# A change to a kernel

A Trainium2 kernel in raw Bass. Each change is traced through the code before it is run; then its result is given, and at the end why.

## The inputs

From the reference program:

~~~python
D_MODEL = 1024
BATCH = 1
SEQ = 1024
DEPTH = 1
N_MEM = 256
HEAD_DIM = 64
MIX_WIDTH = D_MODEL
NSA_HEADS = (MIX_WIDTH // 2) // HEAD_DIM
NSA_KV_GROUPS = 2
NSA_HPG = NSA_HEADS // NSA_KV_GROUPS
NSA_WIDTH = NSA_HEADS * HEAD_DIM
NSA_KV_WIDTH = NSA_KV_GROUPS * HEAD_DIM
CMP_BLOCK = 32
CMP_STRIDE = 16
CMP_HIDDEN = 2 * HEAD_DIM
SEL_BLOCK = 64
SEL_TOPK = 8
WINDOW = 512
Q_BLOCK = 128
RET_HEADS = (MIX_WIDTH - NSA_WIDTH) // HEAD_DIM
RET_WIDTH = RET_HEADS * HEAD_DIM
RET_CHUNK = 128
ROPE_BASE = 10000.0
PROJ_WIDTH = NSA_WIDTH + 6 * NSA_KV_WIDTH + 3 * NSA_HEADS + 4 * RET_WIDTH
PROJ_SPLIT_POINTS = (NSA_WIDTH, NSA_WIDTH + 6 * NSA_KV_WIDTH,
                     NSA_WIDTH + 6 * NSA_KV_WIDTH + 3 * NSA_HEADS)
MEM_HEADS = 4
MEM_WIDTH = MEM_HEADS * HEAD_DIM
N_GROUPS = 4
EXPERTS_PER_GROUP = 8
N_EXPERTS = N_GROUPS * EXPERTS_PER_GROUP
TOP_K_IN_GROUP = 2
EXPERT_FF = D_MODEL // 4
MOE_BLOCK = 128
EPS = 1e-6
NEG_INF = -1e30
FORCE_SCORE = 1e9
~~~

The reference program's inputs, by name, type and shape:

~~~text
x: float32 [1, 1024, 1024]
mem: float32 [1, 256, 1024]
mix_norm: float32 [1, 1024]
w_in: float32 [1, 1024, 3352]
nsa_q_norm: float32 [1, 64]
nsa_kcmp_norm: float32 [1, 64]
nsa_ksel_norm: float32 [1, 64]
nsa_kwin_norm: float32 [1, 64]
cmp_pos_k: float32 [1, 32, 64]
cmp_pos_v: float32 [1, 32, 64]
cmp_k_w1: float32 [1, 2048, 128]
cmp_k_w2: float32 [1, 128, 64]
cmp_v_w1: float32 [1, 2048, 128]
cmp_v_w2: float32 [1, 128, 64]
nsa_out_norm: float32 [1, 512]
ret_out_norm: float32 [1, 512]
w_out: float32 [1, 1024, 1024]
mem_x_norm: float32 [1, 1024]
mem_kv_norm: float32 [1, 1024]
mem_wq: float32 [1, 1024, 256]
mem_wkv: float32 [1, 1024, 512]
mem_q_norm: float32 [1, 64]
mem_k_norm: float32 [1, 64]
mem_wo: float32 [1, 256, 1024]
ffn_norm: float32 [1, 1024]
router_group_w: float32 [1, 1024, 4]
router_group_b: float32 [1, 4]
router_expert_w: float32 [1, 4, 1024, 8]
router_expert_b: float32 [1, 4, 8]
exp_w_gate: float32 [1, 32, 1024, 256]
exp_w_up: float32 [1, 32, 1024, 256]
exp_w_down: float32 [1, 32, 256, 1024]
~~~

## The kernel

This version passes the check below. Parts that the changes do not touch are left out, as marked.

~~~python
from contextlib import ExitStack
import numpy as np
import concourse.bass as bass
from concourse import mybir
F32 = mybir.dt.float32
BF16 = mybir.dt.bfloat16
I32 = mybir.dt.int32
ALU = mybir.AluOpType
ACT = mybir.ActivationFunctionType
AX = mybir.AxisListType
P = 128
D = 1024
S = 1024
# ... lines 14 to 36 left out
RQ, RK, RV, Q, KV1, KV2, RG = range(7)
# ... lines 38 to 54 left out
        self.eng.wait_ge(self.sem, self.base + self.n)
class Memory:
    def __init__(self):
        self.taken = []
def phase_semaphores(nc, m):
    def take(name):
        m.taken.append(nc.alloc_semaphore(name=name))
        return m.taken[-1]
    return take
def bc(ap, shape):
    return ap.to_broadcast(shape)
def heads(ap, n=NH):
    return ap.rearrange("p (h d) -> p h d", h=n)
def phase_project(nc, m, io):
    with ExitStack() as st:
        sem = phase_semaphores(nc, m)
        sb = lambda n, s, d=F32: st.enter_context(nc.sbuf_tensor(n, s, d))
        ps = lambda n: st.enter_context(nc.psum_tensor(n, [P, 512], F32))
        x = sb("x", [P, D])
        grow = sb("grow", [P, D])
        xs = sb("xs", [P, D])
        xT = sb("xT", [P, KT, P])
        rope = sb("rope", [P, 4, 256])
        raw = sb("raw", [P, 7, 512])
        rq, rk, t1, t2 = [sb(n, [P, 512]) for n in "rq rk t1 t2".split()]
        yc, qn = t2, rq
        rqT = sb("rqT", [P, 4, P])
        rkT = sb("rkT", [P, 4, P])
        inT = sb("inT", [P, NH, P])
        qT = sb("qT", [P, 512])
        kd = sb("kd", [P, 2, NG, 2, HD])
        state = sb("state", [P, 4, P])
        gret = sb("gret", [P, 512])
        sg = sb("sg", [P, 512])
        ssx = sb("ssx", [P, 1])
        stat = sb("stat", [P, 16])
        pw = sb("pw", [P, 16])
        ystat = sb("ystat", [P, 16])
        ypw = sb("ypw", [P, 8])
        tp = [ps("tp0"), ps("tp1")]
        pj = [ps("pj0"), ps("pj1")]
        inn = [ps("in0"), ps("in1")]
        yp, sp_ = ps("yp"), ps("stp")
        s = {n: sem("p_" + n) for n in (
            "const_in gret_in x_in rope_in sq xs turned evac proj raw roped inner masked outer ready2 upd y "
            "ms rs qn yms yrs sig qout out oout chain qgain").split()}
        w_in_sem = [sem(f"w_in{c}") for c in range(7)]
        w, at = {}, 0
        for c in (RV, Q, KV1, KV2, RG, RQ, RK):
            n = CHUNKS[c][1]
            w[c] = m.arena[:, at:at + KT * n].rearrange("p (k n) -> p k n", k=KT)
            at += KT * n
        NCH = 21
        xv = io["x"].rearrange("(t p) d -> t p d", p=P)
        rv = io["rope"].rearrange("(t p) n -> t p n", p=P)
        ocv = m.oc_d.rearrange("(t p) d -> t p d", p=P)
        def tiles(eng, body):
            with eng.Fori(0, NT - 1) as i:
                body(i, False)
            body(NT - 1, True)
        with nc.Block() as block:
            @block.sync
            def _(sp):
                sp.dma_start(x[:], xv[0]).then_inc(s["x_in"], 16)
                sp.dma_start(grow[:], io["g_mix"]).then_inc(s["const_in"], 16)
                sp.dma_start(m.early[:], io["early"]).then_inc(s["const_in"], 16)
                sp.dma_start(m.gcol[:], io["gcol"]).then_inc(s["const_in"], 16)
                for c in range(7):
                    at, n = CHUNKS[c]
                    sp.dma_start(w[c], io["w_in"].rearrange("(k p) n -> p k n", p=P)[:, :, at:at + n]
                                 ).then_inc(w_in_sem[c], 16)
                    if c == 0:
                        sp.dma_start(rope[:].rearrange("p a b -> p (a b)"), rv[0]).then_inc(s["rope_in"], 16)
                sp.dma_start(gret[:], io["g_out"][:, 512:1024]).then_inc(s["gret_in"], 16)
                for a in range(2):
                    sp.dma_start(m.w2[:, a, :], (io["cmp_k_w2"], io["cmp_v_w2"])[a]).then_inc(m.w2_in, 16)
                sp.dma_start(m.pos[:].rearrange("p a b -> p (a b)"), io["cmp_pos"]).then_inc(m.w2_in, 16)
                def body(i, last):
                    if not last:
                        sp.wait_ge(s["xs"], i + 1)
# ... lines 135 to 141 stand in the diff
                with sp.Fori(0, NT - 1) as i:
                    body(i, False)
                sp.wait_ge(s["proj"], 7 * (NT - 1) + RQ + 1)
                for a, w1 in enumerate((io["cmp_k_w1"], io["cmp_v_w1"])):
                    sp.dma_start(m.w1[:, a, :].rearrange("q (p n) -> q p n", p=CB // 2),
                                 w1.rearrange("(p q) n -> q p n", q=P)).then_inc(m.w1_in[a], 16)
                body(NT - 1, True)
                sp.wait_ge(s["qout"], 16 * NT)
                sp.wait_ge(s["oout"], 16 * NT)
            @block.scalar
            def _(act):
                squares = raw[:, Q:Q + 2, :].rearrange("p a b -> p (a b)")
                def square(i):
                    act.wait_ge(s["x_in"], 16 * i + 16)
                    nc.scalar.activation(squares, x[:], ACT.Square, accum_out=ssx[:]).then_inc(s["sq"], 1)
                def turn_x(u):
# ... lines 158 to 164 stand in the diff
                    n = CHUNKS[c][1]
                    src = inn[0] if c == RG else pj[c % 2]
                    nc.scalar.activation(raw[:, c, 0:n], src[:, 0:n], ACT.Copy).then_inc(s["raw"], 1)
                def body(i, last):
                    u = 2 + 7 * i
                    evac(i, RQ)
                    if not last:
                        square(i + 1)
                    evac(i, RK)
                    for n, dst in enumerate((rqT, rkT)):
                        act.wait_ge(s["turned"], u + n + 1)
                        nc.scalar.activation(dst[:], tp[n][:].rearrange("p (k q) -> p k q", k=4),
                                             ACT.Copy).then_inc(s["evac"], 1)
# ... lines 178 to 187 stand in the diff
                    act.wait_ge(s["qout"], 16 * i)
                    nc.scalar.activation(qT[:], tp[0][:], ACT.Copy, scale=m.qgain[:]).then_inc(s["evac"], 1)
                    act.wait_ge(s["turned"], u + 4)
                    nc.scalar.activation(m.kcvcT[:, :, bass.ts(i, P)],
                                         tp[1][:, 0:256].rearrange("p (a q) -> p a q", a=2), ACT.Copy)
                    nc.scalar.activation(m.ksT[:, :, bass.ts(i, P)],
                                         tp[1][:, 256:512].rearrange("p (a q) -> p a q", a=2), ACT.Copy,
                                         scale=m.gcol[:, 1:2]).then_inc(s["evac"], 1)
                    act.wait_ge(s["turned"], u + 5)
# ... lines 197 to 204 stand in the diff
                tiles(act, body)
            @block.gpsimd
            def _(pool):
                def body(i, last):
                    pool.wait_ge(s["raw"], 7 * i + 6)
                    nc.gpsimd.tensor_copy(m.vs[:, bass.ts(i, P)], raw[:, KV1, 384:512])
                    nc.gpsimd.tensor_copy(m.vw[:, bass.ts(i, P)], raw[:, KV2, 128:256])
                    pool.wait_ge(s["ms"], i + 2)
                    nc.gpsimd.tensor_tensor(pw[:], stat[:], m.mhalf[:, 0:16], ALU.pow).then_inc(s["rs"], 1)
                    pool.wait_ge(s["yms"], i + 1)
                    nc.gpsimd.tensor_tensor(ypw[:], ystat[:, 0:8], m.mhalf[:, 0:8], ALU.pow).then_inc(s["yrs"], 1)
                pool.wait_ge(s["ms"], 1)
                nc.gpsimd.tensor_tensor(pw[:, 12:13], stat[:, 12:13], m.mhalf[:, 0:1], ALU.pow).then_inc(s["rs"], 1)
                tiles(pool, body)
            @block.vector
            def _(dve):
                def rotate(done, src, dst, cos, sin, last_sem):
                    v = src.rearrange("p (h a d) -> p h a d", h=NH, a=2)
                    o = dst[:].rearrange("p (h a d) -> p h a d", h=NH, a=2)
                    a = t1[:].rearrange("p (h a d) -> p h a d", h=NH, a=2)
                    b = t2[:].rearrange("p (h a d) -> p h a d", h=NH, a=2)
                    c = rope[:, cos, :].rearrange("p (h o d) -> p h o d", h=NH, o=1)
                    sn = rope[:, sin, :].rearrange("p (h o d) -> p h o d", h=NH, o=1)
                    done(nc.vector.tensor_tensor(a, v, bc(c, [P, NH, 2, 32]), ALU.mult))
                    done(nc.vector.tensor_tensor(b, v, bc(sn, [P, NH, 2, 32]), ALU.mult))
                    done(nc.vector.tensor_tensor(o[:, :, 0], a[:, :, 0], b[:, :, 1], ALU.subtract))
                    nc.vector.tensor_tensor(o[:, :, 1], b[:, :, 0], a[:, :, 1], ALU.add).then_inc(last_sem, 1)
                def norm_x(i):
                    nc.vector.scalar_tensor_tensor(xs[:], x[:], pw[:, 12:13], grow[:], ALU.mult,
                                                   ALU.mult).then_inc(s["xs"], 1)
                    dve.wait_ge(s["xs"], i + 1)
                def body(i, last):
                    done = Chain(dve, s["chain"], 4 + NCH * i)
                    dve.wait_ge(s["rope_in"], 16 * i + 16)
                    dve.wait_ge(s["raw"], 7 * i + 1)
                    rotate(done, raw[:, RQ, :], rq, 0, 1, s["roped"])
                    dve.wait_ge(s["roped"], 2 * i + 1)
                    dve.wait_ge(s["raw"], 7 * i + 2)
                    rotate(done, raw[:, RK, :], rk, 2, 3, s["roped"])
                    dve.wait_ge(s["roped"], 2 * i + 2)
                    for h in range(2):
                        dve.wait_ge(s["inner"], 2 * i + h + 1)
                        nc.vector.tensor_tensor(inT[:].rearrange("p (a b) q -> p b a q", b=2)[:, h],
                                                inn[h][:].rearrange("p (a q) -> p a q", a=4),
                                                bc(m.c("tri").unsqueeze(1), [P, 4, P]), ALU.mult).then_inc(s["masked"], 1)
                        dve.wait_ge(s["masked"], 2 * i + h + 1)
                    dve.wait_ge(s["raw"], 7 * i + 6)
                    done(nc.vector.tensor_tensor(t1[:], raw[:, Q, :], raw[:, Q, :], ALU.mult))
                    done(nc.vector.tensor_reduce(stat[:, 0:8], heads(t1[:]), AX.X, ALU.add))
                    done(nc.vector.tensor_tensor(t1[:, 0:128], raw[:, KV1, 256:384], raw[:, KV1, 256:384], ALU.mult))
                    done(nc.vector.tensor_tensor(t1[:, 128:256], raw[:, KV2, 0:128], raw[:, KV2, 0:128], ALU.mult))
                    done(nc.vector.tensor_reduce(stat[:, 8:12], heads(t1[:, 0:256], 4), AX.X, ALU.add))
                    if last:
                        nc.vector.tensor_scalar(stat[:, 0:12], stat[:, 0:12], 1.0 / HD, EPS, ALU.mult,
                                                ALU.add).then_inc(s["ms"], 1)
                    else:
                        done(nc.vector.tensor_scalar(stat[:, 0:12], stat[:, 0:12], 1.0 / HD, EPS, ALU.mult, ALU.add))
                        dve.wait_ge(s["sq"], i + 2)
                        nc.vector.tensor_scalar(stat[:, 12:13], ssx[:], 1.0 / D, EPS, ALU.mult,
                                                ALU.add).then_inc(s["ms"], 1)
                    dve.wait_ge(s["rs"], i + 2)
                    nc.vector.tensor_tensor(heads(qn[:]), heads(raw[:, Q, :]),
                                            bc(pw[:, 0:8].unsqueeze(2), [P, NH, HD]), ALU.mult).then_inc(s["qn"], 1)
                    for b, (c, at) in enumerate(((KV1, 256), (KV2, 0))):
                        for dup in range(2):
                            nc.vector.tensor_tensor(kd[:, b, :, dup, :], heads(raw[:, c, at:at + 128], 2),
# ... lines 271 to 284 stand in the diff
                                                 bc(ystat[:, 8:16].unsqueeze(2), [P, NH, HD]), ALU.subtract))
                    done(nc.vector.tensor_tensor(t1[:], yc[:], yc[:], ALU.mult))
                    done(nc.vector.tensor_reduce(ystat[:, 0:8], heads(t1[:]), AX.X, ALU.add))
                    nc.vector.tensor_scalar(ystat[:, 0:8], ystat[:, 0:8], 1.0 / HD, EPS, ALU.mult,
                                            ALU.add).then_inc(s["yms"], 1)
                    dve.wait_ge(s["sig"], i + 1)
                    done(nc.vector.tensor_tensor(t1[:], raw[:, RG, :], sg[:], ALU.mult))
                    dve.wait_ge(s["gret_in"], 16)
                    done(nc.vector.tensor_tensor(t1[:], t1[:], gret[:], ALU.mult))
                    dve.wait_ge(s["yrs"], i + 1)
                    done(nc.vector.tensor_tensor(heads(yc[:]), heads(yc[:]), bc(ypw[:].unsqueeze(2), [P, NH, HD]),
                                                 ALU.mult))
                    nc.vector.tensor_tensor(sg[:], yc[:], t1[:], ALU.mult).then_inc(s["out"], 1)
                    dve.wait_ge(s["out"], i + 1)
                    if not last:
                        assert done.n == NCH, done.n
                done = Chain(dve, s["chain"])
                done(nc.vector.memset(m.mhalf[:], -0.5))
                done(nc.vector.memset(stat[:], 1.0))
                done(nc.vector.memset(pw[:], 1.0))
                nc.vector.memset(state[:], 0.0).then_inc(s["ready2"], 1)
                dve.wait_ge(s["sq"], 1)
                nc.vector.tensor_scalar(stat[:, 12:13], ssx[:], 1.0 / D, EPS, ALU.mult, ALU.add).then_inc(s["ms"], 1)
                dve.wait_ge(s["rs"], 1)
                dve.wait_ge(s["const_in"], 48)
                norm_x(0)
                done(nc.vector.tensor_scalar(m.qgain[:], m.gcol[:, 0:1], HD ** -0.5, None, ALU.mult))
                nc.vector.tensor_scalar(m.mqgain[:], m.gcol[:, 3:4], HD ** -0.5, None, ALU.mult).then_inc(s["qgain"], 1)
                tiles(dve, body)
            @block.tensor
            def _(pe):
                def turn(bank, pieces):
# ... lines 317 to 333 stand in the diff
                    for k in range(KT):
                        last = nc.tensor.matmul(dst[:, 0:n], xT[:, k, :], w[c][:, k, :],
                                                start=k == 0, stop=k == KT - 1)
                    last.then_inc(s["proj"], 1)
                def body(i, last_tile):
                    u = 2 + 7 * i
# ... lines 340 to 345 stand in the diff
                    turn(1, [rk[:, k * P:(k + 1) * P] for k in range(4)])
                    project(i, Q)
                    pe.wait_ge(s["evac"], u + 2)
                    for h in [0, 2, 4, 6, 1, 3, 5, 7]:
                        r = slice(HD * (h % 2), HD * (h % 2) + HD)
                        last = nc.tensor.matmul(inn[h % 2][:, (h // 2) * P:(h // 2 + 1) * P], rkT[r, h // 2, :],
                                                rqT[r, h // 2, :], start=True, stop=True)
                        if h >= 6:
                            last.then_inc(s["inner"], 1)
                    pe.wait_ge(s["raw"], 7 * i + 3)
                    for a in range(4):
                        last = nc.tensor.matmul(sp_[:, a * P:(a + 1) * P], rk[:, a * P:(a + 1) * P],
# ... lines 358 to 364 stand in the diff
                                         stop=False)
                        for h in (2 * a, 2 * a + 1):
# ... lines 367 to 386 stand in the diff
    with ExitStack() as st:
        sem = phase_semaphores(nc, m)
        sb = lambda n, s, d=F32: st.enter_context(nc.sbuf_tensor(n, s, d))
        ps = lambda n: st.enter_context(nc.psum_tensor(n, [P, 512], F32))
        w2, pos = m.w2, m.pos
        blk = sb("cblk", [P, CB // 2, NG, NC])
        sg = sb("csg", [P, 2 * NCR])
        hid = sb("chid", [P, 2, 2 * NCR])
        kc = sb("ckc", [NC, NG, HD])
        kn = sb("ckn", [NC, NG, 2, HD])
        stat = sb("cstat", [NC, 2])
        pw = sb("cpw", [NC, 2])
        spare = m.arena[:, 2 * m.slot_size:]
        wkv = spare[:, 0:KT * 512].rearrange("p (k n) -> p k n", k=KT)
        mem = spare[:, KT * 512:KT * 512 + T * D].rearrange("p (t d) -> p t d", t=T)
        hT = sb("memT", [P, KT, NMEM])
        squares = hT[:, 0:4, :].rearrange("p k q -> p (k q)")
        kv = sb("memkv", [P, T, 512])
        mkn = sb("memkn", [P, T, 256])
        mstat = sb("memstat", [P, 4 * T])
        mpw = sb("mempw", [P, 4 * T])
        gmem = sb("gmem", [P, D])
        hp = [ps(f"chp{a}") for a in range(2)]
        op, ctp = ps("cop"), ps("ctp")
        tp = [ps("mtp0"), ps("mtp1")]
        pj = [ps("mpj0"), ps("mpj1")]
        s = {n: sem("k_" + n) for n in (
            "late_in blk hid sig act out ms rs kn cturned chain wkv_in mem_in ssq mms mrs normed turned evac "
            "projected kraw kready cleared").split()}
        with nc.Block() as block:
            @block.sync
            def _(sp):
                sp.dma_start(mem, io["mem"].rearrange("(t p) d -> p t d", p=P)).then_inc(s["mem_in"], 16)
                sp.dma_start(gmem[:], io["g_memkv"]).then_inc(s["mem_in"], 16)
                sp.dma_start(wkv, io["mem_wkv"].rearrange("(k p) n -> p k n", p=P)).then_inc(s["wkv_in"], 16)
                sp.dma_start(m.middle[:], io["middle"]).then_inc(s["late_in"], 16)
                sp.dma_start(m.gout[:], io["g_out"][:, 0:512]).then_inc(s["late_in"], 16)
                for e in range(2):
                    load_expert(sp, m, io, e, e)
            @block.scalar
            def _(act):
                def gates(a):
                    act.wait_ge(s["hid"], a + 1)
                    if a:
                        act.wait_ge(s["act"], 1)
                    nc.scalar.activation(sg[:].rearrange("p (g c) -> p g c", g=NG),
                                         hp[a][:, 0:NG * NC].rearrange("p (g c) -> p g c", g=NG)[:, :, 0:NCR],
                                         ACT.Sigmoid).then_inc(s["sig"], 1)
                act.wait_ge(s["mem_in"], 32)
                for t in range(T):
                    nc.scalar.activation(squares, mem[:, t], ACT.Square, accum_out=mstat[:, t:t + 1]).then_inc(s["ssq"], 1)
                    act.wait_ge(s["ssq"], t + 1)
                gates(0)
                for n in range(4):
                    act.wait_ge(s["turned"], n + 1)
                    t, h = divmod(n, 2)
                    nc.scalar.activation(hT[:, 4 * h:4 * h + 4, t * P:(t + 1) * P],
                                         tp[n % 2][:].rearrange("p (k q) -> p k q", k=4), ACT.Copy).then_inc(s["evac"], 1)
                for t in range(T):
                    act.wait_ge(s["projected"], t + 1)
                    nc.scalar.activation(kv[:, t], pj[t][:], ACT.Copy).then_inc(s["kraw"], 1)
                gates(1)
                act.wait_ge(s["cleared"], 1)
                for t in range(T):
                    act.wait_ge(s["turned"], 4 + t + 1)
                    for half in range(2):
                        r = slice(HD * half, HD * half + HD)
                        nc.scalar.activation(m.kmT[r, :, half, t * P:(t + 1) * P],
                                             tp[t % 2][r, 0:256].rearrange("p (k q) -> p k q", k=2), ACT.Copy,
                                             scale=m.gcol[r, 4:5])
                act.wait_ge(s["cturned"], 1)
                for half in range(2):
                    r = slice(HD * half, HD * half + HD)
                    nc.scalar.activation(m.kcT[r, :, half, 0:NCR],
                                         ctp[r, 0:2 * NCR].rearrange("p (g c) -> p g c", g=NG),
                                         ACT.Copy, scale=m.gcol[r, 5:6])
            @block.gpsimd
            def _(pool):
                pool.wait_ge(s["mms"], 1)
                nc.gpsimd.tensor_tensor(mpw[:, 0:T], mstat[:, T:2 * T], m.mhalf[:, 0:T], ALU.pow).then_inc(s["mrs"], 1)
# ... lines 467 to 540 left out
            def _(pe):
# ... lines 542 to 550 left out
                for n in range(4):
                    t, h = divmod(n, 2)
                    pe.wait_ge(s["normed"], t + 1)
                    if n >= 2:
                        pe.wait_ge(s["evac"], n - 1)
                    for k in range(4):
                        last = nc.tensor.transpose(tp[n % 2][:, k * P:(k + 1) * P],
# ... lines 558 to 560 left out
                pe.wait_ge(s["evac"], 4)
# ... lines 562 to 568 left out
                for t in range(T):
                    for k in range(2):
                        last = nc.tensor.transpose(tp[t][:, k * P:(k + 1) * P], mkn[:, t, k * P:(k + 1) * P],
# ... lines 572 to 589 left out
def phase_select(nc, m, io):
    with ExitStack() as st:
        sem = phase_semaphores(nc, m)
        sb = lambda n, s, d=F32: st.enter_context(nc.sbuf_tensor(n, s, d))
        ps = lambda n: st.enter_context(nc.psum_tensor(n, [P, 512], F32))
# ... lines 595 to 602 left out
        tp = [ps("stp0"), ps("stp1")]
        oc = [ps("soc0"), ps("soc1")]
        im, nt = ps("simp_"), ps("snt")
        s = {n: sem("s_" + n) for n in (
            "q_in scored shifted expd probs turned evac outed taken imped impt notsel nturned nevac chain cleared").split()}
# ... lines 608 to 610 left out
        with nc.Block() as block:
# ... lines 612 to 619 left out
            def _(pe):
# ... lines 621 to 628 left out
                def outputs(i):
                    pe.wait_ge(s["probs"], i + 1)
                    if i >= 2:
                        pe.wait_ge(s["evac"], i - 1)
                    for k in range(4):
                        last = nc.tensor.transpose(tp[i % 2][:, k * P:(k + 1) * P], sc[i % 2][:, k * P:(k + 1) * P],
                                                   m.c("ident"))
                    last.then_inc(s["turned"], 1)
                    pe.wait_ge(s["evac"], i + 1)
# ... lines 638 to 668 left out
            def _(act):
# ... lines 670 to 678 left out
                for i in range(NT):
# ... lines 680 to 684 left out
                    nc.scalar.activation(pT[i % 2][:], tp[i % 2][:].rearrange("p (k q) -> p k q", k=4),
                                         ACT.Copy).then_inc(s["evac"], 1)
# ... lines 687 to 744 left out
def phase_attend(nc, m, io):
    units = list(attention_units())
    with ExitStack() as st:
# ... lines 748 to 758 left out
        tp = [st.enter_context(nc.psum_tensor(f"atp{b}", [P, 512], F32)) for b in range(2)]
# ... lines 760 to 770 left out
        with nc.Block() as block:
# ... lines 772 to 794 left out
            def _(pe):
# ... lines 796 to 822 left out
                def turn(u):
                    pe.wait_ge(s["expd"], u + 1)
                    for j, (k, n) in enumerate(pieces[u]):
                        f = first_piece[u] + j
                        if f >= 2:
                            pe.wait_ge((s["evac0"], s["evac1"])[f % 2], f // 2)
                        for b in range(n):
                            last = nc.tensor.transpose(tp[f % 2][:, b * P:(b + 1) * P],
                                                       probs[u % 2][:, (k + b) * P:(k + b + 1) * P], m.c("ident"))
                        last.then_inc(s["turned"], 1)
# ... lines 833 to 846 left out
                for u in range(U + 3):
                    if u < U:
                        scores(u)
                    if 2 <= u < U + 2:
                        turn(u - 2)
                    if u >= 3:
                        values(u - 3)
            def evacuate(eng, copy, u, parity, sem_):
                for j, (k, n) in enumerate(pieces[u]):
                    f = first_piece[u] + j
                    if f % 2 == parity:
# ... lines 858 to 860 left out
                        copy(pT[u % 2][:, k:k + n, :],
                             tp[f % 2][:, 0:n * P].rearrange("p (k q) -> p k q", k=n)).then_inc(sem_, 1)
# ... lines 863 to 885 left out
            def _(dve):
# ... lines 887 to 905 left out
                def finish(i, step):
# ... lines 907 to 912 left out
                    elif step == 2:
# ... lines 914 to 916 left out
                    elif step == 3:
                        done(nc.vector.tensor_tensor(t2[:], t1[:], t1[:], ALU.mult))
                    elif step == 4:
# ... lines 920 to 922 left out
                    elif step == 5:
# ... lines 924 to 933 left out
                for u in range(U + 3 + STEPS):
# ... lines 935 to 941 left out
                    elif i >= 1 and since <= STEPS:
                        finish(i - 1, since)
AGE = dict(A=0, B=1, C=2, D=3, E=4, F=5)
ORDER = "EFDCBA"
TURNS = dict(A=2, B=2, C=1, D=2, E=1, F=2)
def phase_mix(nc, m, io):
    steps = [[(X, st - AGE[X]) for X in ORDER if 0 <= st - AGE[X] < NT] for st in range(NT + 5)]
    use, f = {}, 0
# ... lines 950 to 953 left out
    with ExitStack() as st:
        sem = phase_semaphores(nc, m)
        sb = lambda n, s, d=F32: st.enter_context(nc.sbuf_tensor(n, s, d))
        ps = lambda n, w=512: st.enter_context(nc.psum_tensor(n, [P, w], F32))
# ... lines 958 to 964 left out
        qraw, qn, q2, om = [sb("x" + n, [P, 256]) for n in "qraw qn q2 om".split()]
# ... lines 966 to 969 left out
        tp = [ps("xtp0"), ps("xtp1")]
        pj = [ps("xpj0"), ps("xpj1")]
        qb, ov = ps("xqb"), ps("xov")
        s = {n: sem("x_" + n) for n in (
            "w_in turned evac mmA mmB mmC mmD mmE mmF x1 x2 sqA sqE msA msE msB rsA rsE rsB h1 h3 h3out qraw qn nmax "
# ... lines 975 to 979 left out
        with nc.Block() as block:
# ... lines 981 to 1008 left out
            def _(pe):
                def turn(X, t):
                    f = use[X, t]
                    src = dict(A=lambda k: o[t % 2][:, k * P:(k + 1) * P], B=lambda k: h1[:, k * P:(k + 1) * P],
                               C=lambda k: qn[:, k * P:(k + 1) * P],
                               D=lambda k: pr[:].rearrange("p h c -> p (h c)")[:, k * P:(k + 1) * P],
                               E=lambda k: om[:, k * P:(k + 1) * P], F=lambda k: h3[:, k * P:(k + 1) * P])[X]
                    if X == "A":
                        pe.wait_ge(o_in[t % 2], 32 * (t // 2 + 1))
                    else:
                        ready, n = dict(B=(s["h1"], 1), C=(s["qn"], 1), D=(s["expd"], MH), E=(s["om"], 1), F=(s["h3"], 1))[X]
                        pe.wait_ge(ready, n * (t + 1))
                    for j in range(TURNS[X]):
                        if f + j >= 2:
                            pe.wait_ge(s["evac"], f + j - 1)
                        for k in range(4 if TURNS[X] == 2 else 2):
                            last = nc.tensor.transpose(tp[(f + j) % 2][:, k * P:(k + 1) * P], src(4 * j + k),
                                                       m.c("ident"))
                        last.then_inc(s["turned"], 1)
# ... lines 1028 to 1032 left out
                def product(X, t):
                    pe.wait_ge(s["evac"], use[X, t] + TURNS[X])
                    if X in "AE":
                        first, second = (t, max(0, t - AGE["E"] + 1)) if X == "A" else (min(NT, t + AGE["E"]), t)
                        if first:
                            pe.wait_ge(s["x1"], 2 * first)
# ... lines 1039 to 1043 left out
                    elif X == "B":
# ... lines 1045 to 1050 left out
                    elif X == "F":
# ... lines 1052 to 1057 left out
                    elif X == "C":
# ... lines 1059 to 1064 left out
                    elif X == "D":
# ... lines 1066 to 1073 left out
                for step in steps:
                    for X, t in step:
                        turn(X, t)
# ... lines 1077 to 1079 left out
            def _(act):
                counts = dict(A=(s["mmA"], 2), B=(s["mmB"], 1), C=(s["mmC"], 1), D=(s["mmD"], 1), E=(s["mmE"], 2), F=(s["mmF"], 1))
                def evac(X, t):
                    f = use[X, t]
                    if t:
                        sm, n = counts[X]
                        act.wait_ge(sm, n * t)
                    for j in range(TURNS[X]):
                        act.wait_ge(s["turned"], f + j + 1)
                        k = 4 if TURNS[X] == 2 else 2
                        nc.scalar.activation(turned_to[X][:, 4 * j:4 * j + k, :],
                                             tp[(f + j) % 2][:, 0:k * P].rearrange("p (k q) -> p k q", k=k), ACT.Copy,
                                             scale=m.mqgain[:] if X == "C" else 1.0).then_inc(s["evac"], 1)
                def work(X, t):
# ... lines 1094 to 1096 left out
                    elif X == "E":
                        act.wait_ge(s["x2"], 2 * t + 2)
                        nc.scalar.activation(junk[:], m.x1[:, t, :], ACT.Square, accum_out=ssE[:]).then_inc(s["sqE"], 1)
                    elif X == "B":
                        act.wait_ge(s["mmB"], t + 1)
                        nc.scalar.activation(qraw[:], qb[:, 0:256], ACT.Copy).then_inc(s["qraw"], 1)
                    elif X == "C":
# ... lines 1104 to 1107 left out
                for step in steps:
                    for X, t in step:
                        evac(X, t)
# ... lines 1111 to 1113 left out
            def _(pool):
                for step in steps:
                    for X, t in step:
                        if X in "ABE":
                            ms, rs, a, b, n = dict(A=(s["msA"], s["rsA"], msA, rsA, 1), B=(s["msB"], s["rsB"], stq, pwq, 4),
                                                   E=(s["msE"], s["rsE"], msE, rsE, 1))[X]
# ... lines 1120 to 1122 left out
            def _(dve):
# ... lines 1124 to 1135 left out
                def choose(t):
                    G, E = m.lg[:, t, 0:4], m.lg[:, t, 4:36].rearrange("p (g e) -> p e g", g=4)
# ... lines 1138 to 1144 left out
                def work(X, t):
# ... lines 1146 to 1156 left out
                    elif X == "B":
# ... lines 1158 to 1164 left out
                        nc.vector.tensor_tensor(heads(qn[:], MH), heads(qraw[:], MH),
                                                bc(pwq[:].unsqueeze(2), [P, MH, HD]), ALU.mult).then_inc(s["qn"], 1)
                    elif X == "C":
# ... lines 1168 to 1171 left out
                    elif X == "D":
# ... lines 1173 to 1177 left out
                    elif X == "E":
# ... lines 1179 to 1189 left out
                    elif X == "F":
# ... lines 1191 to 1203 left out
def phase_route(nc, m, io):
    with ExitStack() as st:
        sem = phase_semaphores(nc, m)
        sb = lambda n, s, d=F32: st.enter_context(nc.sbuf_tensor(n, s, d))
        ps = lambda n, w=512: st.enter_context(nc.psum_tensor(n, [P, w], F32))
# ... lines 1209 to 1211 left out
        both = sb("rboth", [P, NT, NE])
# ... lines 1213 to 1235 left out
                nc.tensor.matmul(pp[:, 0:256], m.c("before"), rows, start=True, stop=True)
# ... lines 1237 to 1312 left out
def phase_experts(nc, m, io):
    with ExitStack() as st:
        sem = phase_semaphores(nc, m)
        sb = lambda n, s, d=F32: st.enter_context(nc.sbuf_tensor(n, s, d))
        ps = lambda n, w=512: st.enter_context(nc.psum_tensor(n, [P, w], F32))
# ... lines 1318 to 1325 left out
        tp = [ps("etp0"), ps("etp1")]
# ... lines 1327 to 1336 left out
        with nc.Block() as block:
# ... lines 1338 to 1353 left out
            def _(pool):
                last_round = rounds(pool)
                def gather(b, k, first=False):
                    if not first:
# ... lines 1358 to 1379 left out
            def _(pe):
                def turn_x(b, k):
                    pe.wait_ge(got[k % 2], 32 * b + 16 * (k // 2) + 16)
                    for j in range(2):
                        for c in range(4):
                            last = nc.tensor.transpose(tp[j][:, c * P:(c + 1) * P],
                                                       xg[k % 2][:, (4 * j + c) * P:(4 * j + c + 1) * P],
                                                       m.c("ident"))
                        last.then_inc(s["turned"], 1)
# ... lines 1389 to 1398 left out
                def body(b):
                    for k in range(SLOTS):
# ... lines 1401 to 1408 left out
                        turn_x(b + 1 if k == 3 else b, (k + 1) % 4)
                        if k:
                            down(b, k - 1)
                        elif not isinstance(b, int):
# ... lines 1413 to 1418 left out
                turn_x(0, 0)
                last_round = over_rounds(pe, body)
                down(last_round, 3)
            def keep_y(eng, half, copy, b, k, sem_):
                eng.wait_ge(s["down"], 4 * b + k + 1)
                if not (isinstance(b, int) and b == 0 and k < 2):
                    eng.wait_ge(kept[k % 2], 32 * b + 16 * (k // 2))
                copy(y[k % 2][:, 512 * half:512 * half + 512], yp[half][:]).then_inc(sem_, 1)
            def take_x(eng, half, copy, b, k, sem_):
                eng.wait_ge(s["turned"], 2 * (4 * b + k) + half + 1)
                copy(xT[k % 2][:, 4 * half:4 * half + 4, :],
                     tp[half][:].rearrange("p (k q) -> p k q", k=4)).then_inc(sem_, 1)
            @block.scalar
            def _(act):
                copy = lambda o, a: nc.scalar.activation(o, a, ACT.Copy)
                def body(b):
                    for k in range(SLOTS):
# ... lines 1436 to 1441 left out
                        elif not isinstance(b, int):
# ... lines 1443 to 1449 left out
            def _(dve):
                copy = lambda o, a: nc.vector.tensor_copy(o, a)
                def body(b):
                    for k in range(SLOTS):
# ... lines 1454 to 1460 left out
                        elif not isinstance(b, int):
# ... lines 1462 to 1658 left out
~~~

## The check

Each version is built for the chip and then run in the instruction-level simulator with its race detector on. The run must end, and the outputs must be finite and agree with the reference within bounds. A version can fail by a data race, a semaphore race, a deadlock, NaN or inf, wrong values, a read of memory that it has not written, or a refusal by the build. The simulator fills memory that was never written with NaN and refuses most reads of bytes that still belong to an earlier tile.

## Change 1, to the kernel above

~~~diff
--- before.py
+++ after.py
@@ -135,7 +135,7 @@
                         sp.dma_start(x[:], xv[i + 1]).then_inc(s["x_in"], 16)
                         sp.wait_ge(s["roped"], 2 * i + 2)
                         sp.dma_start(rope[:].rearrange("p a b -> p (a b)"), rv[i + 1]).then_inc(s["rope_in"], 16)
-                    sp.wait_ge(s["evac"], 7 * i + 5)
+                    sp.wait_ge(s["evac"], 7 * i + (5 if last else 7))
                     sp.dma_start(m.q_d[i], qT[:]).then_inc(s["qout"], 16)
                     sp.wait_ge(s["out"], i + 1)
                     sp.dma_start(ocv[i, :, 512:1024], sg[:]).then_inc(s["oout"], 16)
@@ -158,7 +158,7 @@
                     for h in range(2):
                         act.wait_ge(s["turned"], u + h + 1)
                         nc.scalar.activation(xT[:, 4 * h:4 * h + 4, :],
-                                             tp[1 - h][:].rearrange("p (k q) -> p k q", k=4),
+                                             tp[h][:].rearrange("p (k q) -> p k q", k=4),
                                              ACT.Copy).then_inc(s["evac"], 1)
                 def evac(i, c):
                     act.wait_ge(s["proj"], 7 * i + c + 1)
@@ -178,10 +178,12 @@
                         evac(i, RV + n)
                     evac(i, KV1)
                     evac(i, KV2)
-                    act.wait_ge(s["raw"], 7 * i + 6)
+                    evac(i, RG)
+                    if not last:
+                        turn_x(u + 2)
+                        u += 2
+                    act.wait_ge(s["raw"], 7 * i + 7)
                     nc.scalar.activation(m.gate[:, bass.ts(i, 24)], raw[:, KV2, 256:280], ACT.Sigmoid)
-                    evac(i, RG)
-                    act.wait_ge(s["raw"], 7 * i + 7)
                     act.wait_ge(s["oout"], 16 * i)
                     nc.scalar.activation(sg[:], raw[:, RG, :], ACT.Sigmoid).then_inc(s["sig"], 1)
                     act.wait_ge(s["turned"], u + 3)
@@ -197,8 +199,6 @@
                     nc.scalar.activation(m.kwT[:, :, bass.ts(i, P)],
                                          tp[0][:, 0:256].rearrange("p (a q) -> p a q", a=2), ACT.Copy,
                                          scale=m.gcol[:, 2:3]).then_inc(s["evac"], 1)
-                    if not last:
-                        turn_x(u + 5)
                 square(0)
                 turn_x(0)
                 act.wait_ge(s["qgain"], 1)
@@ -271,14 +271,14 @@
                                                     bc(pw[:, 8 + 2 * b:10 + 2 * b].unsqueeze(2), [P, NG, HD]),
                                                     ALU.mult).then_inc(s["qn"], 1)
                     dve.wait_ge(s["qn"], 5 * i + 5)
+                    if not last:
+                        norm_x(i + 1)
                     dve.wait_ge(s["y"], i + 1)
                     dve.wait_ge(s["upd"], i + 1)
                     st2 = state[:].rearrange("p a b -> p (a b)")
                     done(nc.vector.tensor_tensor(st2, st2, sp_[:], ALU.add))
                     nc.vector.tensor_tensor(st2, st2, m.c("gammac"), ALU.mult).then_inc(s["ready2"], 1)
                     dve.wait_ge(s["ready2"], i + 2)
-                    if not last:
-                        norm_x(i + 1)
                     done(nc.vector.tensor_reduce(ystat[:, 0:8], heads(yp[:]), AX.X, ALU.add))
                     done(nc.vector.tensor_scalar(ystat[:, 8:16], ystat[:, 0:8], 1.0 / HD, None, ALU.mult))
                     done(nc.vector.tensor_tensor(heads(yc[:]), heads(yp[:]),
@@ -317,17 +317,15 @@
                     for k, p in enumerate(pieces):
                         last = nc.tensor.transpose(tp[bank][:, k * P:(k + 1) * P], p, m.c("ident"))
                     last.then_inc(s["turned"], 1)
-                def turn_x(i, u):
+                def turn_x(i, u, first=False):
                     pe.wait_ge(s["xs"], i + 1)
                     for h in range(2):
-                        if not isinstance(u, int) or u + h > 1:
+                        if not first:
                             pe.wait_ge(s["evac"], u + h - 1)
-                        turn(1 - h, [xs[:, (4 * h + k) * P:(4 * h + k + 1) * P] for k in range(4)])
+                        turn(h, [xs[:, (4 * h + k) * P:(4 * h + k + 1) * P] for k in range(4)])
                 def project(i, c):
                     n = CHUNKS[c][1]
-                    if c == 0:
-                        pe.wait_ge(s["evac"], 2 + 7 * i)
-                    elif c >= 2:
+                    if c >= 2:
                         pe.wait_ge(s["raw"], 7 * i + c - 1)
                     pe.wait_ge(w_in_sem[c], 16)
                     dst = inn[0] if c == RG else pj[c % 2]
@@ -340,6 +338,7 @@
                     project(i, RQ)
                     project(i, RK)
                     pe.wait_ge(s["roped"], 2 * i + 1)
+                    pe.wait_ge(s["evac"], u)
                     turn(0, [rq[:, k * P:(k + 1) * P] for k in range(4)])
                     project(i, RV)
                     pe.wait_ge(s["roped"], 2 * i + 2)
@@ -358,7 +357,11 @@
                                                 raw[:, RV, a * P:(a + 1) * P], start=True, stop=True)
                     last.then_inc(s["upd"], 1)
                     project(i, KV1)
+                    project(i, KV2)
                     pe.wait_ge(s["masked"], 2 * i + 2)
+                    project(i, RG)
+                    if not last_tile:
+                        turn_x(i + 1, u + 2)
                     pe.wait_ge(s["ready2"], i + 1)
                     for a in range(4):
                         nc.tensor.matmul(yp[:, a * P:(a + 1) * P], rqT[:, a, :], state[:, a, :], start=True,
@@ -367,20 +370,23 @@
                             last = nc.tensor.matmul(yp[:, h * HD:(h + 1) * HD], inT[:, h, :],
                                                     raw[:, RV, h * HD:(h + 1) * HD], start=False, stop=h % 2 == 1)
                     last.then_inc(s["y"], 1)
-                    project(i, KV2)
-                    project(i, RG)
                     pe.wait_ge(s["qn"], 5 * i + 1)
-                    pe.wait_ge(s["evac"], u + 1)
-                    turn(0, [qn[:, k * P:(k + 1) * P] for k in range(4)])
+                    if last_tile:
+                        pe.wait_ge(s["evac"], u + 1)
+                        turn(0, [qn[:, k * P:(k + 1) * P] for k in range(4)])
+                        u -= 2
+                    else:
+                        pe.wait_ge(s["evac"], u + 3)
+                        turn(0, [qn[:, k * P:(k + 1) * P] for k in range(4)])
                     pe.wait_ge(s["qn"], 5 * i + 5)
+                    pe.wait_ge(s["evac"], u + 4)
                     turn(1, [raw[:, KV1, 0:128], raw[:, KV1, 128:256]] +
                          [kd[:, 0, g].rearrange("p a d -> p (a d)") for g in range(NG)])
-                    pe.wait_ge(s["evac"], u + 3)
+                    pe.wait_ge(s["evac"], u + 5)
                     turn(0, [kd[:, 1, g].rearrange("p a d -> p (a d)") for g in range(NG)])
-                    if not last_tile:
-                        turn_x(i + 1, u + 5)
                 pe.wait_ge(s["const_in"], 48)
-                turn_x(0, 0)
+                turn_x(0, 0, True)
+                pe.wait_ge(s["evac"], 2)
                 tiles(pe, body)
 def phase_keys(nc, m, io):
     T = 2
~~~

### Trace

1. The hunks in order.
 - SP: the wait before the `q_d` store goes from `evac` 7i+5 to 7i+7, except on the last tile. It guards `qT`.
 - ACT `turn_x`: source `tp[1 - h]` becomes `tp[h]`.
 - ACT body: `evac(i, RG)` moves ahead of the gate sigmoid, `turn_x(u + 2)` follows it, then `u += 2`. The gate now waits for `raw` 7i+7.
 - ACT body end: `turn_x(u + 5)` is removed.
 - DVE: `norm_x(i + 1)` moves from after the `ready2` wait to before the `y` wait. It touches `xs`, `x`, `pw`.
 - PE `turn_x`: a `first` flag and bank `h`. In `project`, the c == 0 wait on `evac` goes.
 - PE body: a wait for `evac` u before the rq turn.
 - PE body: KV2, RG and `turn_x(i + 1, u + 2)` move ahead of the yp matmuls.
 - PE tail: new `evac` waits, `u -= 2` on the last tile, and `evac` >= 2 before the loop.

2. Numbering of `turned` and `evac`, with u = 2+7i.
 - PE turns, tiles 0 to 6: rq u+1 (tp0), rk u+2 (tp1), x halves u+3 (tp0) and u+4 (tp1), qn u+5 (tp0), raw/kd u+6 (tp1), kd u+7 (tp0).
 - ACT: rqT u+1, rkT u+2, then `turn_x(u + 2)` waits for `turned` u+3 and u+4 and gives `evac` u+3 and u+4. After `u += 2` it waits for old u+5, u+6 and u+7.
 - Tile 0: 3 to 9. Tile 3: 24 to 30. Tile 6: 45 to 51.
 - Tile 7: u = 51, neither side does the x turn, and qn/raw/kd are 52+2 = 54, 55, 56 on both sides. ACT leaves u alone there.
 - Every turn's number and bank match the ACT read.

3. SP's constant. `qT` is evacuation u+5 = 7i+7 for i < 7, and u+3 = 7i+5 = 54 on the last tile. The conditional `(5 if last else 7)` gives exactly these.

4. Is each bank free when PE rewrites it?
 - rq in tp0 waits for `evac` u. For tile 1 that is 9, the kd evacuation of tile 0. rk in tp1 follows the same wait and needs only 8.
 - x half 0 waits for (u+2)-1 = u+1, the rqT copy. Half 1 waits for u+2, the rkT copy.
 - qn waits for u+3, raw/kd for u+4, kd for u+5. Each is the previous occupant of its bank.
 - Last tile: qn waits for u+1 = 52. After `u -= 2`, raw/kd waits for 49+4 = 53 (rkT), and kd waits for 49+5 = 54 (qT). All are exact.
 - Start: `first=True` skips both waits on untouched banks. The later `evac` >= 2 covers both halves.

5. `project(i, RQ)` lost its wait. Can it read `xT` too early, or overwrite pj0 too early?
 - For tile i+1 PE has already passed `evac` u+4, so both `xT` halves are written. Tile 0 has `evac` >= 2. The last tile follows nonlast tile 6, where that wait exists.
 - pj0 last held KV1, pj1 last held KV2. PE also passed `evac` u+5 (qT), and ACT issued that only after `act.wait_ge(s["raw"], 7 * i + 7)`. Both are drained by a semaphore chain.

6. Does ACT overwrite `xT` while tile i's projections still read it?
 - `turn_x(u + 2)` follows `evac(i, RG)`, whose wait is `proj` 7i+7, the last chunk. All seven products are done. Its `turned` wait comes later still.

7. The earlier projections.
 - KV2 writes pj1 after `raw` 7i+4, which is Q's evacuation. KV1 writes pj0 after 7i+3, RV's evacuation.
 - RG writes inn[0]; the DVE mask reads it, and `masked` 2i+2 stands before `project(i, RG)`.
 - Next tile's inner product in inn[0] is behind `evac` of that tile, which ACT reaches after `raw` 7i+7.
 - `proj` increments keep the order RQ, RK, RV, Q, KV1, KV2, RG, so ACT's `7 * i + c + 1` still names the right chunk.

8. `norm_x(i + 1)`: are its operands ready and its target free?
 - `pw[:, 12:13]` is under `rs` i+2, waited for before qn. That follows `ms` i+2, which follows `sq` i+2, and the square waited for `x_in`.
 - `xs` of tile i was read by the transposes before this tile. DVE has passed `raw` 7i+1, and ACT issued that evacuation after waiting for those `turned` counts.
 - SP reloads `x` for tile i+2 only after `xs` i+2, so no load overtakes the read.
 - `norm_x` does not use `done`, so NCH = 21 holds.

9. Could the new wait for `xs` i+2 before yp form a cycle?
 - Tile 0: PE does RQ to Q, inner, upd, KV1, KV2 (`raw` 4), `masked` 2, RG (`raw` 5), then waits for `xs` 2.
 - DVE needs `raw` 6, `sq` 2, `rs` 2 and `qn` 5. ACT reaches `raw` 6 from `proj` 6, already given; the pool needs `ms` 2.
 - `sq` 2 needs `x_in` 32, which SP issues after `xs` 1. None needs `y`.
 - DVE then posts `xs` 2 and waits for `y` 1 and `upd` 1. PE turns x, needs `ready2` 1, present from the start, and posts `y`.
 - Middle tile 3: SP's load of tile 4 needs body 2 finished, that is `evac` 21 and `out` 3. ACT posts the first from tile 2's qn turn; the second follows `y` 3, `sig` 3 and `yrs` 3, all from tile 2.
 - Last tile: no x turn and no `norm_x`; `y` 8 needs `ready2` 8 only.

10. Other buffers on a changed schedule.
 - `qn` is `rq`: it is written after `raw` 7i+6, and PE turned rq before that with ACT's wait on `turned` u+1. yp reads `rqT`, not rq.
 - `raw[:, RG]` of tile i-1 is read in DVE's tail. ACT passes `turned` u+1 of tile i first, which needs `roped`, later on DVE.
 - `square(i + 1)` writes raw chunks Q and KV1. ACT has already waited for the previous tile's raw/kd turn, and that turn waited for `qn` 5i of that tile, behind the pool's copies through `rs`.
 - `kd` is rewritten after `raw` of the next tile; ACT had waited for all the previous turns.
 - `sg` still sits behind `oout` 16i. The gate reads `raw[:, KV2]`, with `raw` 7i+7 covering 7i+6.
 - yp and `sp_` of the next tile follow its `roped` waits, which DVE reaches after reading both.

11. DMA semaphores. The next `x_in` is issued after `xs`, which follows ACT's wait for the former count. `qout` i+1 and `oout` i+1 are issued only after ACT has passed its waits for 16i. No two unfinished increments of one of these semaphores can meet one wait.

12. Omitted lines include the `Chain` class and parts of later phases, none of which the diff edits. The riskiest new access is ACT's write of tile i+1 into the single `xT` inside tile i; `proj` 7i+7 in `evac(i, RG)` closes it. The two counting schemes for the last tile also agree. The forecast is that the version passes.

Verdict before the run: it passes the check (chance of passing: 93 in 100).

### Result

The version passed the check.

## Why change 1 passed

A near version failed with a data race:

~~~text
PsumBankConflict: PSUM bank conflict (core 0): PE WRITE(in0) and the earlier DVE READ(in0) both use PSUM bank 4, partitions 0-31, and nothing orders them: the earlier instruction is DVE instruction #17 and engine PE is only synchronized with DVE instructions through #16.
Prior Instruction I-356 : DVE TensorTensor wait:S[p_inner]>=R[DVE_tmp_333] out=[dt.float32@inT_set:[[1024, 128], [256, 4], [1, 128]]] in=[dt.float32@in0_set:[[512, 128], [1, 512]], dt.float32@early_set+128:[[768, 128], [0, 4], [1, 128]]] op=AluOpType.mult  update:S[p_masked]++1
[cut]
~~~

From that version to this one:

~~~diff
--- before.py
+++ after.py
@@ -359,8 +359,8 @@
                     project(i, KV1)
                     project(i, KV2)
+                    pe.wait_ge(s["masked"], 2 * i + 2)
                     project(i, RG)
                     if not last_tile:
                         turn_x(i + 1, u + 2)
-                    pe.wait_ge(s["masked"], 2 * i + 2)
                     pe.wait_ge(s["ready2"], i + 1)
                     for a in range(4):
~~~

The tightest place is `in0`, which has two uses in one tile. DVE reads the inner products from it to build `inT`, and `project(i, RG)` then overwrites it through `dst = inn[0] if c == RG else pj[c % 2]`. The change brings RG ahead of the `yp` matmuls, so little lies between the two uses.

RG's own wait, `raw` 7i+5, counts ACT evacuations and says nothing about DVE's read. In this version `pe.wait_ge(s["masked"], 2 * i + 2)` stands directly before `project(i, RG)`. Both mask products, the one that reads `in0` included, have then finished.

The near version has that wait after RG and `turn_x`. Its message names PE's write of `in0` against DVE #17, the TensorTensor that reads `in0_set`, writes `inT_set` and increments `p_masked`, with PE synchronized only through #16. The missing edge is the increment that the moved line waits for.

The rule is in the message, and the PSUM page also has it: two engines on one bank and quadrant must be ordered. That page reports a `PSUM_COLLISION` error and mostly wrong data for a colliding reader on trn2. The near version on a chip was not run.

The single `xT` is kept by ACT's wait for `proj` 7i+7 before `turn_x(u + 2)`.

The trace in hindsight. The forecast was right. Step 7 decided it: it names DVE's read of `inn[0]` and places `masked` 2i+2 before `project(i, RG)`, the edge whose absence the near version's run reports.

Step 9 is false in its words "`y` 8 needs `ready2` 8 only". On the last tile PE also passes `masked` 16 and, for RG, `raw` 54 before `yp`. The finding of no cycle stands.

The counts of steps 2 to 4 recount correctly: 3 to 9, 24 to 30, 45 to 51, then 54 to 56. Step 12 ranked `xT` as the riskiest access; the near run shows `in0` one line from failure. The passing run settles the doubts about cycles and bank reuse for the checker.

To carry over. When a matmul that reuses another result's PSUM bank is moved earlier, check that a wait from which the former reader's completion follows, such as one on that reader's own semaphore, still stands before it on the tensor queue; a wait on another engine's evacuations does not cover that reader unless that engine had itself waited for it.
